# A change to a kernel

A Trainium2 kernel in raw Bass for eight cores. Each change is traced through the code before it is run; then its result is given, and at the end why.

## The inputs

From the reference program:

~~~python
D_MODEL = 1024
BATCH = 2
SEQ = 8192
DEPTH = 1
HEAD_DIM = 64
GRID_W = 64
NA_HEADS = 8
NA_KH_MAX = 8
NA_KW = 16
NA_QCB = NA_KW
NA_SPAN = 2 * NA_KW
SW_HEADS = 8
SW_KV_HEADS = 2
SW_WINDOW = 128
SW_BLOCK = 128
T5_BUCKETS = 32
T5_MAX_DIST = 128
FFN_HIDDEN = -(-8 * D_MODEL // (3 * 256)) * 256
A_W = NA_HEADS * HEAD_DIM
B_QW = SW_HEADS * HEAD_DIM
B_KVW = SW_KV_HEADS * HEAD_DIM
IN_WIDTHS = [A_W, A_W, A_W, B_QW, B_KVW, B_KVW, D_MODEL, D_MODEL]
IN_WIDTH = sum(IN_WIDTHS)
IN_SPLITS = list(np.cumsum(IN_WIDTHS)[:-1])
RMS_EPS = 1e-6
NEG_INF = -1e30
def setup_inputs(seed: int = 0) -> dict:
    key = jax.random.key(seed)
    ks = jax.random.split(key, 18)
    f32 = jnp.float32
    def w(k, shape, fan_in):
        return jax.random.normal(k, shape, f32) * fan_in ** -0.5
    def gain(k, shape):
        return 1.0 + 0.05 * jax.random.normal(k, shape, f32)
    return {
        "x": jax.random.normal(ks[0], (BATCH, SEQ, D_MODEL), f32),
        "norm_mix": gain(ks[1], (DEPTH, D_MODEL)),
        "w_in": w(ks[2], (DEPTH, D_MODEL, IN_WIDTH), D_MODEL),
        "q_norm_a": gain(ks[3], (DEPTH, HEAD_DIM)),
        "k_norm_a": gain(ks[4], (DEPTH, HEAD_DIM)),
        "rpb_a": 0.1 * jax.random.normal(ks[5], (DEPTH, 2 * NA_KH_MAX - 1, 2 * NA_KW - 1, NA_HEADS), f32),
        "q_norm_b": gain(ks[6], (DEPTH, HEAD_DIM)),
        "k_norm_b": gain(ks[7], (DEPTH, HEAD_DIM)),
        "sink_b": 1.0 + 0.5 * jax.random.normal(ks[8], (DEPTH, SW_HEADS), f32),
        "t5_table": 0.1 * jax.random.normal(ks[9], (T5_BUCKETS, SW_HEADS), f32),
        "w_branch_a": w(ks[10], (DEPTH, A_W, D_MODEL), A_W),
        "w_branch_b": w(ks[11], (DEPTH, B_QW, D_MODEL), B_QW),
        "w_out": w(ks[12], (DEPTH, D_MODEL, D_MODEL), D_MODEL),
        "norm_ffn": gain(ks[13], (DEPTH, D_MODEL)),
        "w_gate": w(ks[14], (DEPTH, D_MODEL, FFN_HIDDEN), D_MODEL),
        "w_up": w(ks[15], (DEPTH, D_MODEL, FFN_HIDDEN), D_MODEL),
        "w_down": w(ks[16], (DEPTH, FFN_HIDDEN, D_MODEL), FFN_HIDDEN),
    }
~~~

## The kernel

This version passes the check below. Parts that the changes do not touch are left out, as marked.

~~~python
import numpy as np
import concourse.bass as bass
import concourse.mybir as mybir
from concourse.bass_utils import run_bass_kernel_spmd
F32 = mybir.dt.float32
BF16 = mybir.dt.bfloat16
AF = mybir.ActivationFunctionType
ALU = mybir.AluOpType
AX = mybir.AxisListType
NCORES = 8
D = 1024
T = 8192
TOK = 2048
NT = 16
NE = 20
# ... lines 16 to 20 left out
MYBASE = 17920
SB_TOP = 229376
TOTAL = SB_TOP - MYBASE
_TILE_ORDER = np.arange(128).reshape(2, 8, 8).transpose(1, 0, 2).reshape(128)
def _t5_bucket(rel):
    half = 16
# ... lines 27 to 57 left out
def _build_tabB(t5):
# ... lines 59 to 61 left out
    for jb in range(3):
# ... lines 63 to 65 left out
        vals = np.where(ok[:, :, None], vals, np.float32(NEG))
        out[jb] = np.transpose(vals, (0, 2, 1))
    return np.ascontiguousarray(np.transpose(out, (1, 0, 2, 3)).reshape(128, 3 * 1024))
def build_program():
    nc = bass.Bass("TRN2", target_bir_lowering=False)
    PE, DVE, ACT, POOL, SP = nc.tensor, nc.vector, nc.scalar, nc.gpsimd, nc.sync
    def din(name, shape, dt=F32):
        return nc.dram_tensor(name, list(shape), dt, kind="ExternalInput").ap()
    xe = din("xe", [NE * 128, D])
    w_grp = {"vA": din("w_va", [128, 4096]), "kA": din("w_ka", [128, 4096]), "qA": din("w_qa", [128, 4096]),
# ... lines 76 to 87 stand in the diff
    w_y = din("w_y", [8, 128, 1024])
    w_out = din("w_out", [128, 8192])
    w_gu = din("w_gu", [NFC, 128, 2048])
    w_dn = din("w_dn", [NFC, 128, 1024])
# ... lines 92 to 94 left out
    def at(name, shape, dt, rel):
        nbytes = int(np.prod(shape[1:])) * (4 if dt == F32 else 2)
        assert rel % 32 == 0, (name, rel)
        assert rel + nbytes <= TOTAL, (name, rel, nbytes, TOTAL)
        return nc.alloc_sbuf_tensor_at(name, list(shape), dt, offset=MYBASE + rel)
# ... lines 100 to 104 left out
    tabBsb = at("tabBsb", [128, 3, 1024], BF16, 74848)
    ZA = 80992
# ... lines 107 to 129 stand in the diff
    grow = at("grow", [1, D], F32, Z1 + 20480)
# ... lines 131 to 137 stand in the diff
    ZS = ZQ + 16384
    sq = [at("sq%d" % i, [128, 16, 65], F32, ZS + 4160 * i) for i in range(2)]
    qn = [at("qn%d" % i, [128, 1024], BF16, ZS + 8320 + 2048 * i) for i in range(3)]
    TAIL = ZS + 16384
    ssq = [at("ssq%d" % i, [128, 16], F32, TAIL + 64 * i) for i in range(3)]
    rstd = [at("rstd%d" % i, [128, 16], F32, TAIL + 192 + 64 * i) for i in range(3)]
    identf = at("identf", [128, 128], F32, TAIL + 384)
    assert TAIL + 384 + 512 <= CB
    VA = [at("VA%d" % i, [128, 10, 520], BF16, Z1 + 10400 * i) for i in range(2)]
    PT = [at("PT%d" % i, [128, 4, 320], BF16, Z1 + 20800 + 2560 * i) for i in range(6)]
    PR = [at("PR%d" % i, [128, 768], BF16, Z1 + 36160 + 1536 * i) for i in range(3)]
# ... lines 149 to 179 left out
    sgb = [at("sgb%d" % i, [128, 512], F32, x) for i, x in enumerate([ZB + 16384, ZS + 10240])]
    x2t = [at("x2t%d" % i, [128, D], F32, ZX + 4096 * i) for i in range(2)]
    d_at = [ZF + 12288, ZQ + 8192] + [ZO + 2048 * i for i in range(8)] + [ZX + 8192 + 2048 * i for i in range(4)]
    d_at += [ZB + 2048 * i for i in range(6)] + [CB, CB + 2048]
    WD = [at("WD%d" % j, [128, D], BF16, d_at[j]) for j in range(NFC)]
    ps = nc.alloc_psum_tensor("ps", [128, 4096], F32)
    def bank(k, n=1):
        return ps[:, 512 * k:512 * (k + n)]
    def bankbf(k, n=1):
        return ps[:, 512 * k:512 * (k + n)].bitcast(BF16)
    def sem(name):
# ... lines 191 to 206 stand in the diff
    s_recA, s_nA, s_otA, s_oA = sem("recA"), sem("nA"), sem("otA"), sem("oA")
    s_wg = [sem("wg%d" % i) for i in range(4)]
    s_gmm, s_tanh, s_sig = sem("gmm"), sem("tanh"), sem("sig")
    s_gst = [sem("gst%d" % i) for i in range(3)]
    s_sB, s_expB, s_mulB, s_pvB = sem("sB"), sem("expB"), sem("mulB"), sem("pvB")
    s_denB, s_recB, s_nB, s_otB, s_oB = sem("denB"), sem("recB"), sem("nB"), sem("otB"), sem("oB")
    s_wy = [sem("wy%d" % i) for i in range(8)]
    s_wout = sem("wout")
    s_gl = [sem("gl%d" % i) for i in range(6)]
    s_xl2 = [sem("xl2_%d" % i) for i in range(4)]
    s_st2 = [sem("st2_%d" % i) for i in range(4)]
    s_ya, s_yb, s_t1, s_t2, s_yadd = sem("ya"), sem("yb"), sem("t1"), sem("t2"), sem("yadd")
    s_xmm, s_res, s_sq2, s_var2, s_rs2 = sem("xmm"), sem("res"), sem("sq2"), sem("var2"), sem("rs2")
    s_h2, s_h2tr, s_h2T = sem("h2"), sem("h2tr"), sem("h2T")
    s_wgu = [sem("wgu%d" % j) for j in range(11)]
    s_wd = [sem("wd%d" % j) for j in range(6)]
    s_gu, s_silu, s_u, s_dmm, s_fin = sem("gu"), sem("silu"), sem("u"), sem("dmm"), sem("fin")
    s_x2l = [sem("x2l%d" % i) for i in range(2)]
    s_ost = [sem("ost%d" % i) for i in range(2)]
    SPAN = [0, 8, 24, 32]
    CBS = (0, 3, 1, 2)
    VAR = [0, 1, 1, 2]
# ... lines 229 to 235 stand in the diff
        return hTh, (e if e < 2 else e - 16) * 128
# ... lines 237 to 245 stand in the diff
        return 10 * (j // 4) + 3 + 2 * (j % 4)
# ... lines 247 to 255 stand in the diff
        STEPS += [("X", x // 2, x % 2), ("Y", (10 + x) // 8, (10 + x) % 8)]
    STEPS += [("X", x // 2, x % 2) for x in range(22, 32)]
    H2_AT = {STEPS.index(("X", t, 1)) + 2: t for t in range(NT)}
    TR_AT = {STEPS.index(("X", t, 1)) + 4: t for t in range(NT)}
    def pe_program():
        def x_turn(e):
            if e == 0:
                PE.wait_ge(s_ident, 1)
            PE.wait_ge(s_hs, e + 1)
            if e > 0:
                PE.wait_ge(s_hT, e)
            pT = bankbf(0)
            for c in range(8):
                ins = PE.transpose(out=pT[:, c * 128:(c + 1) * 128], in_=hb[e % 4][:, c * 128:(c + 1) * 128],
                                   identity=ident[:])
            ins.then_inc(s_xtr, 1)
# ... lines 272 to 277 stand in the diff
            PE.wait_ge(s_hT, e + 1)
            if e == 0:
# ... lines 280 to 291 stand in the diff
                if e == 1:
                    PE.wait_ge(s_w["kvB"], 16)
                ins = project(e, "kvB", bank(bk + 1)[:, 0:256])
            ins.then_inc(s_proj, 1)
# ... lines 296 to 305 stand in the diff
            ins.then_inc(s_ttr, 1)
        def q_group(tt):
# ... lines 308 to 320 stand in the diff
            if tt == 0:
                PE.wait_ge(s_w["qB"], 32)
            project(tt + 2, "qB", bank(bk + 1)).then_inc(s_proj, 1)
        def scores_A(n):
            hh, cb, kt = unitsA[n]
            q0, q1 = quads(kt)
# ... lines 327 to 334 stand in the diff
            if n < 10:
                PE.wait_ge(s_turn, NE + 2 * q1 + 2)
            for pl in range(2):
                p = 2 * hh + pl
                for par in range(2):
                    hp = 64 * par
                    k0 = kt * 256 + 4 * SPAN[cb]
                    ins = PE.matmul(bank(b0 + par)[:, pl * nq:(pl + 1) * nq],
# ... lines 343 to 346 left out
        def values_A(j):
            n = pv_unit(j)
# ... lines 349 to 355 stand in the diff
            if j % 8 == 0:
                PE.wait_ge(s_va[(j // 8) % 2], 16 * (j // 16 + 1))
            for a, k in enumerate([2 * m + 1, 2 * m + 2, 2 * m, 2 * m + 3]):
# ... lines 359 to 362 left out
                for h in range(4):
                    hd = 4 * hh + 2 * (h % 2) + h // 2
                    ins = PE.matmul(bank(bk)[:, 65 * (hd % 4):65 * (hd % 4) + 65],
# ... lines 366 to 375 left out
            ins.then_inc(s_otA, 1)
        def gate(g):
# ... lines 378 to 387 stand in the diff
                ins = PE.matmul(bank(gate_bank(g)), lhsT=wgr[q % 4][:, c, :], rhs=hT[:, c, u * 512:(u + 1) * 512],
                                start=(c == 0), stop=(c == 7))
            ins.then_inc(s_gmm, 1)
        def scores_B(n):
# ... lines 392 to 397 left out
            for g in range(2):
                ins = PE.matmul(bank(b0 + g), lhsT=KBT[g * 64:(g + 1) * 64, (t + j) * 128:(t + j + 1) * 128],
                                rhs=QBT[g * 64:(g + 1) * 64, t], start=True, stop=True)
            ins.then_inc(s_sB, 1)
        def values_B(t):
# ... lines 403 to 409 stand in the diff
                n = 3 * t + j
                PE.wait_ge(s_mulB, n + 1)
                for h in range(8):
                    g = h // 4
                    ins = PE.matmul(bank(4 + g)[:, 65 * (h % 4):65 * (h % 4) + 65],
# ... lines 415 to 445 left out
        def output(t, half):
# ... lines 447 to 452 left out
            if x < 2:
                PE.wait_ge(s_tanh, 63 + x)
# ... lines 455 to 472 left out
        PE.wait_ge(s_gv, 16)
        for half in range(2):
            ins = PE.matmul(bank(1 + half), lhsT=onesrow[:], rhs=grow[:, half * 512:(half + 1) * 512],
                            start=True, stop=True)
        ins.then_inc(s_gbc, 1)
        x_turn(0)
        for e in range(LEAD):
# ... lines 480 to 489 stand in the diff
        for tt in range(NT):
            q_group(tt)
            turn(NE - 2 + tt)
        gate(0)
        gate(1)
        turn(NE + 14)
        gate(2)
        turn(NE + 15)
# ... lines 498 to 529 left out
        for u in range(4):
# ... lines 531 to 551 left out
            for i in range(4):
# ... lines 553 to 560 left out
                for c in range(2):
                    for j in range(NFC):
# ... lines 563 to 566 left out
                        ins = PE.matmul(bank(d0 + c), lhsT=uT[j][:, i * 128:(i + 1) * 128],
                                        rhs=WD[j][:, c * 512:(c + 1) * 512], start=(j == 0), stop=(j == NFC - 1))
                ins.then_inc(s_dmm, 1)
# ... lines 570 to 577 stand in the diff
            dst, c0 = hT_of(e)
            DVE.wait_ge(s_xtr, e + 1)
            DVE.tensor_copy(out=dst[:, :, c0:c0 + 128],
                            in_=bankbf(0).rearrange("p (a t) -> p a t", a=8)).then_inc(s_hT, 1)
        def reduce(m):
            nh = width(m) // 64
            DVE.wait_ge(s_sq, m + 1)
            if m >= 3:
                DVE.wait_ge(s_rstd, m - 2)
            DVE.tensor_reduce(out=ssq[m % 3][:, 0:nh], in_=sq[m % 2][:, 0:nh, :], axis=AX.X,
                              op=ALU.add).then_inc(s_red, 1)
        def normalize(m):
            w, nh, s = width(m), width(m) // 64, m % 3
            DVE.wait_ge(s_rstd, m + 1)
            if m >= 3:
                DVE.wait_ge(s_ttr, m - 2)
            DVE.tensor_tensor(
                out=qn[s][:, 0:w].rearrange("p (h d) -> p h d", d=64),
                in0=bank(proj_bank(m), 2)[:, 0:w].rearrange("p (h d) -> p h d", d=64),
                in1=rstd[s][:, 0:nh].unsqueeze(2).to_broadcast([128, nh, 64]), op=ALU.mult).then_inc(s_qn, 1)
        def weigh_A(n):
# ... lines 599 to 602 left out
            if n == 0:
                DVE.wait_ge(s_tab, 7)
# ... lines 605 to 618 left out
        def divide_A(j):
# ... lines 620 to 626 left out
            DVE.tensor_tensor(out=ot[i][:].rearrange("p (h d) -> p h d", d=64), in0=ov[:, :, 0:64],
                              in1=rdenA[i][:].unsqueeze(2).to_broadcast([128, 4, 64]),
                              op=ALU.mult).then_inc(s_nA, 1)
        def weigh_B(n):
            t, j = n // 3, n % 3
            DVE.wait_ge(s_expB, n + 1)
            if n == 0:
                DVE.wait_ge(s_tab, 10)
            if n >= 6:
                DVE.wait_ge(s_pvB, n // 3 - 1)
            DVE.tensor_tensor(out=PTb[n % 6][:], in0=PRb[n % 2][:], in1=tabBsb[:, j, :],
                              op=ALU.mult).then_inc(s_mulB, 1)
        def divide_B(t):
# ... lines 640 to 650 left out
            DVE.tensor_tensor(
                out=otb[t % 2][:].rearrange("p (r g d) -> p g r d", r=4, g=2), in0=ov[:, :, :, 0:64],
                in1=rdenB[:].rearrange("p (b h) -> p b h", b=2).unsqueeze(3).to_broadcast([128, 2, 4, 64]),
                op=ALU.mult).then_inc(s_nB, 1)
        def combine(k):
# ... lines 656 to 662 left out
            DVE.tensor_tensor(out=t1s[k % 2][:], in0=bank(k % 2), in1=gl[k % 6][:, 0:512],
                              op=ALU.mult).then_inc(s_t1, 1)
            DVE.wait_ge(s_yb, k + 1)
            DVE.tensor_tensor(out=t2s[k % 2][:], in0=bank(2 + k % 2), in1=gl[k % 6][:, 512:1024],
                              op=ALU.mult).then_inc(s_t2, 1)
        def residual(t, half):
            DVE.wait_ge(s_xmm, 2 * t + half + 1)
            if half == 0:
                DVE.wait_ge(s_xl2[t % 4], 16 * (t // 4 + 1))
            v = xt2[t % 4][:, half * 512:(half + 1) * 512]
            DVE.tensor_tensor(out=v, in0=bank(6 + half), in1=v, op=ALU.add).then_inc(s_res, 1)
        def h2_scale(t):
            DVE.wait_ge(s_rs2, t + 1)
            if t == 0:
                DVE.wait_ge(s_gv, 32)
            if t >= 2:
                DVE.wait_ge(s_h2tr, t - 1)
            DVE.scalar_tensor_tensor(out=h2b[t % 2][:], in0=xt2[t % 4][:], scalar=rs2[:, t:t + 1], in1=gvec[:],
# ... lines 681 to 717 stand in the diff
                divide_A(j)
        divide_A(31)
# ... lines 720 to 724 left out
        for i, (kind, a, b) in enumerate(STEPS):
# ... lines 726 to 734 left out
        for u in range(4):
            for j in range(NFC):
# ... lines 737 to 740 left out
                DVE.tensor_tensor(out=uT[j][:], in0=bank(2 * s + 1), in1=sgb[s][:], op=ALU.mult).then_inc(s_u, 1)
            for i in range(4):
# ... lines 743 to 745 left out
                DVE.tensor_tensor(out=x2t[tile % 2][:], in0=bank(4 + 2 * (i % 2), 2), in1=x2t[tile % 2][:],
                                  op=ALU.add).then_inc(s_fin, 1)
    def act_program():
        def x_square(e):
            ACT.wait_ge(s_xld[e % 8], 16 * (e // 8 + 1))
            if e >= 4:
                ACT.wait_ge(s_xtr, e - 3)
# ... lines 753 to 763 stand in the diff
            ACT.wait_ge(s_proj, m + 1)
            if m == 0:
                ACT.wait_ge(s_ones, 2)
            if width(m) == 640:
                ACT.activation(out=VB[:, m - 1, :, 0:64],
                               in_=bank(proj_bank(m) + 1)[:, 128:256].rearrange("p (h d) -> p h d", d=64),
                               func=AF.Copy).then_inc(s_vb, 1)
            if m >= 2:
                ACT.wait_ge(s_red, m - 1)
            ACT.activation(out=sq[m % 2][:, 0:nh, 0:64],
                           in_=bank(proj_bank(m), 2)[:, 0:w].rearrange("p (h d) -> p h d", d=64),
                           func=AF.Square).then_inc(s_sq, 1)
        def turned(m):
            pT = bankbf(turn_bank(m))
            ACT.wait_ge(s_ttr, m + 1)
            if m < NE:
                ins = ACT.activation(out=KAv[:, :, m // 2, :, m % 2, :],
                                     in_=pT[:, 0:512].rearrange("p (a b c) -> p a b c", b=8, c=16), func=AF.Copy)
                if width(m) == 640:
                    ins = ACT.activation(out=KBT[:, (m - 1) * 128:m * 128], in_=pT[:, 512:640], func=AF.Copy)
# ... lines 784 to 790 stand in the diff
                                         func=AF.Copy, scale=sc[:, 0:1])
            ins.then_inc(s_turn, 1)
        def exp_A(n):
# ... lines 794 to 798 left out
            ACT.activation(out=PR[n % 3][:, 0:4 * nq].rearrange("p (b x) -> p b x", b=2),
                           in_=bank(2 * (n % 2), 2).rearrange("p (b x) -> p b x", b=2)[:, :, 0:2 * nq],
                           func=AF.Exp).then_inc(s_expA, 1)
        def out_A(j):
# ... lines 803 to 805 left out
            ACT.activation(out=QAT[:, 4 * m:4 * m + 4, 2 * hh:2 * hh + 2, 32 * cb:32 * cb + 32].rearrange("p t a x -> p a t x"),
                           in_=bankbf(4 + j % 2)[:, 528:784].rearrange("p (a t x) -> p a t x", a=2, x=32),
                           func=AF.Copy).then_inc(s_oA, 1)
        def gate_tanh(g):
# ... lines 810 to 812 left out
            ACT.activation(out=th[g % 3][:], in_=bank(gate_bank(g)), func=AF.Tanh, scale=0.5).then_inc(s_tanh, 1)
        def exp_B(n):
# ... lines 815 to 818 left out
            ACT.activation(out=PRb[n % 2][:], in_=bank(b0, 2), func=AF.Exp).then_inc(s_expB, 1)
        def out_B(t):
            ACT.wait_ge(s_otB, t + 1)
            ACT.activation(
# ... lines 823 to 825 left out
                func=AF.Copy).then_inc(s_oB, 1)
# ... lines 827 to 834 left out
        def h2_copy(t):
            ACT.wait_ge(s_h2tr, t + 1)
            ACT.activation(out=hT[:, :, t * 128:(t + 1) * 128],
# ... lines 838 to 845 stand in the diff
                v = tabAsb[:, (k - 1) * HS:k * HS]
                ACT.activation(out=v, in_=v, func=AF.Exp).then_inc(s_tab, 1)
            else:
                if k == 7:
# ... lines 850 to 871 stand in the diff
            turned(NE - 2 + tt)
            if 1 <= tt <= 10:
                table_step(tt - 1)
        gate_tanh(0)
        gate_tanh(1)
        turned(NE + 14)
# ... lines 878 to 885 stand in the diff
                out_A(j)
# ... lines 887 to 906 left out
        for u in range(4):
            for j in range(NFC):
# ... lines 909 to 914 left out
                ACT.activation(out=sgb[s][:], in_=bank(2 * s), func=AF.Silu).then_inc(s_silu, 1)
    def pool_program():
# ... lines 917 to 924 stand in the diff
                               op0=ALU.mult, op1=ALU.add).then_inc(s_var, 1)
            POOL.wait_ge(s_var, e + 1)
# ... lines 927 to 938 stand in the diff
            POOL.wait_ge(s_red, m + 1)
            if m >= 3:
                POOL.wait_ge(s_qn, m - 2)
            POOL.tensor_tensor(out=rstd[s][:, 0:nh], in0=ssq[s][:, 0:nh], in1=mhalf[:, 0:nh],
                               op=ALU.pow).then_inc(s_rstd, 1)
# ... lines 944 to 947 left out
        def gate_sig(g):
# ... lines 949 to 951 left out
            POOL.wait_ge(s_tanh, g + 1)
            if g >= 3:
                POOL.wait_ge(s_gst[g % 3], 16 * (g // 3))
            POOL.tensor_scalar(out=sg[g % 3][:], in0=th[g % 3][:], scalar1=0.5, scalar2=0.5,
                               op0=ALU.mult, op1=ALU.add).then_inc(s_sig, 1)
# ... lines 957 to 966 left out
        def x2_rstd(t):
            POOL.wait_ge(s_sq2, t + 1)
            POOL.tensor_scalar(out=rs2[:, t:t + 1], in0=ssq2[:, t:t + 1], scalar1=1.0 / D, scalar2=EPS,
                               op0=ALU.mult, op1=ALU.add).then_inc(s_var2, 1)
# ... lines 971 to 975 left out
        POOL.wait_ge(s_setp, 1)
# ... lines 977 to 1002 stand in the diff
            if e == 12:
# ... lines 1004 to 1011 stand in the diff
            rsqrt(NE + tt)
        for g in range(3):
            gate_sig(g)
        for n in range(NA):
            for g in GATE_AT[n]:
                gate_sig(g)
            if n == 8:
                POOL.wait_ge(s_turn, 36)
# ... lines 1020 to 1025 left out
        POOL.dma_start(out=Wout[:].rearrange("p c n -> p (c n)"), in_=w_out).then_inc(s_wout, 16)
# ... lines 1027 to 1060 left out
    def sp_program():
        def x_load(e):
            if e >= 4:
                SP.wait_ge(s_hs, max(e - 5, 1))
            SP.dma_start(out=xt[e % 8][:], in_=xe[e * 128:(e + 1) * 128, :]).then_inc(s_xld[e % 8], 16)
        def v_store(e):
            SP.wait_ge(s_vev, e + 1)
# ... lines 1068 to 1074 stand in the diff
                SP.wait_ge(s_pvA, 8 * (k - 1))
            SP.dma_start(
                out=VA[k % 2][:], in_=vscr.rearrange("k b h c x -> k (b h c) x")[:, c0:c0 + 128].rearrange(
                    "k n x -> n k x")).then_inc(s_va[k % 2], 16)
        def gate_store(g):
            q, u = g // 4, g % 4
            SP.wait_ge(s_sig, g + 1)
            SP.dma_start(out=gts[u, q // 2][:, (q % 2) * 512:(q % 2) * 512 + 512],
                         in_=sg[g % 3][:]).then_inc(s_gst[g % 3], 16)
        def gate_load(k):
            u, c = k // 8, k % 8
            if k >= 6:
                SP.wait_ge(s_t2, k - 5)
            for g in (8 * c + u, 8 * c + 4 + u):
                SP.wait_ge(s_gst[g % 3], 16 * (g // 3 + 1))
            SP.dma_start(out=gl[k % 6][:], in_=gts[u, c]).then_inc(s_gl[k % 6], 16)
        def x2_load(t):
            if t >= 4:
                SP.wait_ge(s_st2[t % 4], 16 * (t // 4))
                SP.wait_ge(s_h2, t - 3)
            SP.dma_start(out=xt2[t % 4][:], in_=xe[(t + 2) * 128:(t + 3) * 128, :]).then_inc(s_xl2[t % 4], 16)
        def x2_store(t):
            SP.wait_ge(s_res, 2 * t + 2)
            SP.dma_start(out=out[t * 128:(t + 1) * 128, :], in_=xt2[t % 4][:]).then_inc(s_st2[t % 4], 16)
        def x2t_load(tile):
            if tile < 2:
                SP.wait_ge(s_st2[tile], 64)
                SP.wait_ge(s_h2, 16)
            else:
                SP.wait_ge(s_ost[tile % 2], 16 * (tile // 2))
# ... lines 1105 to 1131 stand in the diff
            gate_store(g)
        for n in range(NA):
# ... lines 1134 to 1140 left out
        SP.wait_ge(s_hs, NE)
        SP.dma_start(out=gvec[:], in_=gffn.partition_broadcast(128)).then_inc(s_gv, 16)
        SP.wait_ge(s_oA, 32)
# ... lines 1144 to 1160 left out
        for tile in range(NT):
            SP.wait_ge(s_fin, tile + 1)
            SP.dma_start(out=out[tile * 128:(tile + 1) * 128, :], in_=x2t[tile % 2][:]).then_inc(s_ost[tile % 2], 16)
            if tile + 2 < NT:
                x2t_load(tile + 2)
        SP.wait_ge(s_ost[0], 128)
        SP.wait_ge(s_ost[1], 128)
# ... lines 1168 to 1176 left out
def _host_inputs(x, norm_mix, w_in, q_norm_a, k_norm_a, rpb_a, q_norm_b, k_norm_b, sink_b, t5_table,
# ... lines 1178 to 1185 left out
    wba = f(w_branch_a[0]).reshape(4, 128, 8, 128).transpose(2, 1, 0, 3)
    wbb = f(w_branch_b[0]).reshape(2, 4, 64, 8, 128).transpose(3, 0, 2, 1, 4).reshape(8, 128, 4, 128)
    wg = f(w_gate[0]).reshape(8, 128, NFC, 128).transpose(2, 1, 0, 3)
    wu = f(w_up[0]).reshape(8, 128, NFC, 128).transpose(2, 1, 0, 3)
    shared = {
        "w_va": cols(1024, 1536), "w_ka": cols(512, 1024), "w_qa": cols(0, 512),
        "w_qb": f(qb).reshape(128, 4096), "w_kvb": cols(2048, 2304),
        "w_gt": f(gt).reshape(16, 128, 1024),
        "w_y": f(np.stack([wba, wbb], axis=2)).reshape(8, 128, 1024),
        "w_out": f(f(w_out[0]).reshape(8, 128, D).transpose(1, 0, 2)).reshape(128, 8 * D),
# ... lines 1196 to 1204 stand in the diff
    tabAs = [_build_tabA(rpb, s) for s in range(4)]
    in_maps = []
# ... lines 1207 to 1222 stand in the diff
def kernel(**inputs):
    if "nc" not in _CACHE:
# ... lines 1225 to 1228 left out
    outp = np.empty((2, T, D), dtype=np.float32)
    for c in range(NCORES):
        b, s = c // 4, c % 4
        o = np.empty((NT, 128, D), dtype=np.float32)
# ... lines 1233 to 1235 left out
~~~

## The check

Each version is built for the chip and then run in the instruction-level simulator with its race detector on. The run must end, and the outputs must be finite and agree with the reference within bounds. A version can fail by a data race, a semaphore race, a deadlock, NaN or inf, wrong values, a read of memory that it has not written, or a refusal by the build. The simulator fills memory that was never written with NaN and refuses most reads of bytes that still belong to an earlier tile.

## Change 1, to the kernel above

~~~diff
--- before.py
+++ after.py
@@ -76,12 +76,7 @@
              "qB": din("w_qb", [128, 4096]), "kvB": din("w_kvb", [128, 2048])}
     gmix = din("gmix", [1, D])
     gffn = din("gffn", [1, D])
-    qna = din("qna", [64, 1])
-    kna = din("kna", [64, 1])
-    qnb = din("qnb", [64, 1])
-    knb = din("knb", [64, 1])
-    sink = din("sink", [1, 8])
-    vmask = din("vmask", [128, NE])
+    consts = din("consts", [128, 32])
     tabA = din("tabA", [128, 6 * HS])
     tabB = din("tabB", [128, 3 * 1024])
     w_gt = din("w_gt", [16, 128, 1024])
@@ -107,23 +102,23 @@
     tabAsb = at("tabAsb", [128, 6 * HS], BF16, ZA)
     KAT = at("KAT", [128, 4, NE * 128], BF16, ZA + 15360)
     Z1 = ZA + 35840
-    CB = TOTAL - 5088
+    CB = TOTAL - 5216
     gvec = at("gvec", [128, D], F32, CB)
     ident = at("ident", [128, 128], BF16, CB + 4096)
     SM = CB + 4096 + 256
     qsA = at("qsA", [128, 1], F32, SM)
     qsB = at("qsB", [128, 1], F32, SM + 32)
-    gtmp = at("gtmp", [128, 4], F32, SM + 64)
     sinkexp = at("sinkexp", [128, 8], F32, SM + 96)
     mhalf = at("mhalf", [128, 16], F32, SM + 128)
     ssqx = at("ssqx", [128, NE], F32, SM + 192)
     rsx = at("rsx", [128, NE], F32, SM + 288)
     ssq2 = at("ssq2", [128, NT], F32, SM + 384)
     rs2 = at("rs2", [128, NT], F32, SM + 448)
-    vms = at("vms", [128, NE], F32, SM + 512)
+    cst = at("cst", [128, 32], F32, SM + 704)
+    vms = cst[:, 12:32]
     rdenA = [at("rdenA%d" % i, [128, 4], F32, SM + 608 + 32 * i) for i in range(2)]
     rdenB = at("rdenB", [128, 8], F32, SM + 672)
-    assert SM + 704 <= TOTAL
+    assert SM + 832 <= TOTAL
     Wsb = {"vA": at("WvA", [128, 8, 512], BF16, Z1), "kA": at("WkA", [128, 8, 512], BF16, Z1 + 8192),
            "kvB": at("WkvB", [128, 8, 256], BF16, Z1 + 16384)}
     xt = [at("xt%d" % i, [128, D], F32, 4096 * i) for i in range(8)]
@@ -131,7 +126,9 @@
     onesrow = at("onesrow", [1, 128], F32, Z1 + 24576)
     hTh = at("hTh", [128, 8, 512], BF16, Z1 + 36864)
     hb = [at("hb%d" % i, [128, D], BF16, Z1 + 25600 + 2048 * i) for i in range(4)]
-    vst = [at("vst%d" % i, [128, 8, 65], BF16, Z1 + 51200 + 1056 * i) for i in range(3)]
+    NV = 5
+    vst = [at("vst%d" % i, [128, 8, 65], BF16, Z1 + (51200 + 1056 * i if i < 3 else 33792 + 1056 * (i - 3)))
+           for i in range(NV)]
     ZQ = Z1 + 54368
     Wsb["qA"] = at("WqA", [128, 8, 512], BF16, ZQ)
     Wsb["qB"] = at("WqB", [128, 8, 512], BF16, ZQ + 8192)
@@ -191,16 +188,16 @@
         return nc.alloc_semaphore(name)
     s_setp, s_ident, s_ones = sem("setp"), sem("ident"), sem("ones")
     s_xld = [sem("xld%d" % i) for i in range(8)]
-    s_gv, s_vms, s_small = sem("gv"), sem("vms"), sem("small")
-    s_gbc, s_gvec = sem("gbc"), sem("gvec")
+    s_gv, s_cst, s_gbc = sem("gv"), sem("cst"), sem("gbc")
     s_w = {k: sem("w_" + k) for k in w_grp}
+    s_vA2 = sem("w_vA2")
     s_tabA, s_tabB = sem("tabA"), sem("tabB")
     s_stat, s_var, s_rsx, s_hs = sem("stat"), sem("var"), sem("rsx"), sem("hs")
     s_xtr, s_hT = sem("xtr"), sem("hT")
-    s_vmm, s_vev, s_vone, s_vone2 = sem("vmm"), sem("vev"), sem("vone"), sem("vone2")
-    s_vst = [sem("vst%d" % i) for i in range(3)]
+    s_vmm, s_vev, s_vone, s_scale = sem("vmm"), sem("vev"), sem("vone"), sem("scale")
+    s_vst = [sem("vst%d" % i) for i in range(NV)]
     s_proj, s_vb, s_sq, s_red = sem("proj"), sem("vb"), sem("sq"), sem("red")
-    s_rstd, s_qn, s_ttr, s_turn, s_qs = sem("rstd"), sem("qn"), sem("ttr"), sem("turn"), sem("qs")
+    s_rstd, s_qn, s_ttr, s_turn = sem("rstd"), sem("qn"), sem("ttr"), sem("turn")
     s_tab, s_zero = sem("tab"), sem("zero")
     s_va = [sem("va%d" % i) for i in range(2)]
     s_sA, s_expA, s_mulA, s_pvA = sem("sA"), sem("expA"), sem("mulA"), sem("pvA")
@@ -229,7 +226,7 @@
     NA, NB, NGATE = 80, 48, 64
     unitsA = [(hh, cb, kt) for cb in CBS for hh in range(2) for kt in range(10)]
     KAv = KAT[:].rearrange("p a (k b x c) -> p a k b x c", b=8, x=2, c=16)
-    VONES = (0, 1, 2, 3, 4, 18, 19)
+    VONES = (0, 1, 5, 6, 18, 19)
     def hT_of(e):
         if 2 <= e <= 17:
             return hT, (e - 2) * 128
@@ -237,9 +234,9 @@
     def width(m):
         return 1024 if m >= NE else 640 if 1 <= m <= 18 else 512
     def proj_bank(m):
-        return 2 * ((m - NE) % 3) if m >= NE else 1 + 2 * (m % 2)
+        return (3, 1, 6)[(m - NE) % 3] if m >= NE else 0 if m == 19 else 1 + 2 * (m % 2)
     def turn_bank(m):
-        return 6 + (m - NE) % 2 if m >= NE else 6
+        return 5 * ((m - NE) % 2) if m >= NE else 5
     def quads(kt):
         return max(kt - 2, 0), min(kt, 7)
     def pv_unit(j):
@@ -247,9 +244,14 @@
     PV_AT = {n: [j for j in range(32) if pv_unit(j) + 2 == n] for n in range(NA)}
     OT_AT = {n: [j for j in range(32) if pv_unit(j) + 4 == n] for n in range(NA)}
     GATE_AT = {n: range(3 + 29 * n // NA, 3 + 29 * (n + 1) // NA) for n in range(NA)}
-    LEAD = 3
+    LEAD = 5
+    FRONT = {}
+    for e in range(NE):
+        if e % 4 != 3:
+            FRONT[e] = LEAD + len(FRONT)
+    assert len(FRONT) == NE - LEAD and all(e <= FRONT[e] for e in FRONT)
     def gate_bank(g):
-        return 2 + g if g < 3 else 6 + g % 2
+        return 1 + g if g < 2 else 6 + g % 2
     GATE_B = {n: range(33 + 31 * n // NB, 33 + 31 * (n + 1) // NB) for n in range(NB)}
     STEPS = [("Y", 0, c) for c in range(8)] + [("Y", 1, 0), ("Y", 1, 1)]
     for x in range(22):
@@ -272,6 +274,8 @@
         def project(e, group, pb):
             src, c0 = hT_of(e)
             for c in range(8):
+                if e == 0 and group == "vA" and c == 4:
+                    PE.wait_ge(s_vA2, 16)
                 ins = PE.matmul(pb, lhsT=src[:, c, c0:c0 + 128], rhs=Wsb[group][:, c, :], start=(c == 0), stop=(c == 7))
             return ins
         def v_group(e):
@@ -280,12 +284,14 @@
                 PE.wait_ge(s_w["vA"], 16)
             if e >= 2:
                 PE.wait_ge(s_vev, e - 1)
-            project(e, "vA", bank(5 + 2 * (e % 2))).then_inc(s_vmm, 1)
+            project(e, "vA", bank(6 + e % 2)).then_inc(s_vmm, 1)
         def k_group(e):
             bk = proj_bank(e)
             if e == 0:
                 PE.wait_ge(s_w["kA"], 16)
-            if e >= 2:
+            if e == 19:
+                PE.wait_ge(s_hT, NE)
+            elif e >= 2:
                 PE.wait_ge(s_qn, e - 1)
             ins = project(e, "kA", bank(bk))
             if width(e) == 640:
@@ -296,10 +302,10 @@
         def turn(m):
             pT = bankbf(turn_bank(m))
             PE.wait_ge(s_qn, m + 1)
-            if m == NE + 1:
-                PE.wait_ge(s_vev, NE)
-            elif m > 0:
-                PE.wait_ge(s_turn, m if m <= NE else m - 1)
+            if 0 < m < NE:
+                PE.wait_ge(s_turn, m)
+            elif m > NE:
+                PE.wait_ge(s_turn, m - 1)
             for c in range(width(m) // 128):
                 ins = PE.transpose(out=pT[:, c * 128:(c + 1) * 128], in_=qn[m % 3][:, c * 128:(c + 1) * 128],
                                    identity=ident[:])
@@ -308,13 +314,12 @@
             bk = proj_bank(NE + tt)
             if tt == 0:
                 PE.wait_ge(s_hT, NE)
-                PE.wait_ge(s_qn, 19)
+                PE.wait_ge(s_qn, 18)
                 PE.wait_ge(s_w["qA"], 32)
             elif tt == 1:
-                PE.wait_ge(s_qn, 20)
+                PE.wait_ge(s_qn, 19)
             elif tt == 2:
-                PE.wait_ge(s_qn, 20)
-                PE.wait_ge(s_vev, 19)
+                PE.wait_ge(s_vev, NE)
             else:
                 PE.wait_ge(s_qn, NE + tt - 2)
             project(tt + 2, "qA", bank(bk))
@@ -327,8 +332,10 @@
             nq = 64 * (q1 - q0 + 1)
             b0 = 2 * (n % 2)
             if n == 0:
+                PE.wait_ge(s_turn, 35)
+                PE.wait_ge(s_tanh, 1)
+            elif n == 1:
                 PE.wait_ge(s_qn, 36)
-            elif n == 1:
                 PE.wait_ge(s_tanh, 2)
             else:
                 PE.wait_ge(s_expA, n - 1)
@@ -349,7 +356,7 @@
             hh, cb, kt = unitsA[n]
             m, base, bk = j % 4, n - kt, 4 + j % 2
             if j < 2:
-                PE.wait_ge(s_tanh, 3)
+                PE.wait_ge(s_turn, 36)
                 PE.wait_ge(s_zero, 1)
             else:
                 PE.wait_ge(s_oA, j - 1)
@@ -378,10 +385,8 @@
             q, u = g // 4, g % 4
             if u == 0:
                 PE.wait_ge(s_wg[q % 4], 16 * (q // 4 + 1))
-            if g < 3:
-                PE.wait_ge(s_qn, 35 if g == 2 else 34)
-            elif g < 5:
-                PE.wait_ge(s_turn, 36 if g == 3 else 35)
+            if g < 4:
+                PE.wait_ge(s_qn, 35 if g >= 2 else 34)
             else:
                 PE.wait_ge(s_tanh, g - 1)
             for c in range(8):
@@ -403,7 +408,7 @@
             if t == 0:
                 PE.wait_ge(s_oA, 32)
                 PE.wait_ge(s_vb, 18)
-                PE.wait_ge(s_vone2, 1)
+                PE.wait_ge(s_scale, 2)
             else:
                 PE.wait_ge(s_oB, t)
             for j in range(3):
@@ -480,10 +485,10 @@
             x_turn(e + 1)
             v_group(e)
         for e in range(NE):
-            if e + LEAD + 1 < NE:
-                x_turn(e + LEAD + 1)
-            if e + LEAD < NE:
-                v_group(e + LEAD)
+            if e in FRONT:
+                if FRONT[e] + 1 < NE:
+                    x_turn(FRONT[e] + 1)
+                v_group(FRONT[e])
             if e >= 2:
                 turn(e - 2)
             k_group(e)
@@ -570,8 +575,6 @@
     def dve_program():
         def h_scale(e):
             DVE.wait_ge(s_rsx, e + 1)
-            if e == 0:
-                DVE.wait_ge(s_gvec, 2)
             DVE.scalar_tensor_tensor(out=hb[e % 4][:], in0=xt[e % 8][:], scalar=rsx[:, e:e + 1], in1=gvec[:],
                                      op0=ALU.mult, op1=ALU.mult).then_inc(s_hs, 1)
         def h_copy(e):
@@ -681,37 +684,43 @@
                                      op0=ALU.mult, op1=ALU.mult).then_inc(s_h2, 1)
         DVE.wait_ge(s_setp, 2)
         DVE.tensor_copy(out=ident[:], in_=identf[:]).then_inc(s_ident, 1)
+        DVE.wait_ge(s_gbc, 1)
+        DVE.tensor_copy(out=gvec[:], in_=bank(1, 2))
         h_scale(0)
         for e in range(LEAD + 1):
             h_copy(e)
             h_scale(e + 1)
         for e in range(NE):
-            if e + LEAD + 2 < NE:
-                h_scale(e + LEAD + 2)
-            if e + LEAD + 1 < NE:
-                h_copy(e + LEAD + 1)
+            if e in FRONT:
+                if FRONT[e] + 2 < NE:
+                    h_scale(FRONT[e] + 2)
+                if FRONT[e] + 1 < NE:
+                    h_copy(FRONT[e] + 1)
             if e >= 1:
                 normalize(e - 1)
             reduce(e)
             if e == 1:
-                DVE.wait_ge(s_small, 144)
-                DVE.scalar_tensor_tensor(out=qsA[:], in0=gtmp[:, 0:1], scalar=8.0, in1=gtmp[:, 1:2],
+                DVE.wait_ge(s_cst, 16)
+                DVE.scalar_tensor_tensor(out=qsA[:], in0=cst[:, 0:1], scalar=8.0, in1=cst[:, 1:2],
                                          op0=ALU.mult, op1=ALU.mult)
-                DVE.scalar_tensor_tensor(out=qsB[:], in0=gtmp[:, 2:3], scalar=8.0, in1=gtmp[:, 3:4],
-                                         op0=ALU.mult, op1=ALU.mult).then_inc(s_qs, 1)
-                DVE.wait_ge(s_vms, 16)
+                DVE.scalar_tensor_tensor(out=qsB[:], in0=cst[:, 2:3], scalar=8.0, in1=cst[:, 3:4],
+                                         op0=ALU.mult, op1=ALU.mult).then_inc(s_scale, 1)
                 DVE.tensor_copy(out=VB[:, :, :, 64:65],
                                 in_=vms[:, 1:19].unsqueeze(2).unsqueeze(3).to_broadcast([128, 18, 2, 1])
-                                ).then_inc(s_vone2, 1)
+                                ).then_inc(s_scale, 1)
         for tt in range(NT):
             reduce(NE + tt)
             normalize(NE - 1 + tt)
+            if tt == 2:
+                DVE.wait_ge(s_proj, NE)
+                for i in (3, 4):
+                    DVE.wait_ge(s_vst[i], 16 * len(range(i, NE, NV)))
+            if 2 <= tt < 8:
+                DVE.memset(PT[tt - 2][:, :, 0:64], 0.0)
+                ins = DVE.memset(PT[tt - 2][:, :, 256:320], 0.0)
+                if tt == 7:
+                    ins.then_inc(s_zero, 1)
         normalize(NE + 15)
-        DVE.wait_ge(s_proj, NE)
-        for i in range(6):
-            DVE.memset(PT[i][:, :, 0:64], 0.0)
-            ins = DVE.memset(PT[i][:, :, 256:320], 0.0)
-        ins.then_inc(s_zero, 1)
         for n in range(NA):
             weigh_A(n)
             for j in PV_AT[n]:
@@ -753,11 +762,11 @@
             ACT.activation(out=hb[e % 4][:], in_=xt[e % 8][:], func=AF.Square,
                            accum_out=ssqx[:, e:e + 1]).then_inc(s_stat, 1)
         def v_copy(e):
-            i = e % 3
+            i = e % NV
             ACT.wait_ge(s_vmm, e + 1)
-            if e >= 3:
-                ACT.wait_ge(s_vst[i], 16 * (e // 3))
-            ACT.activation(out=vst[i][:, :, 0:64], in_=bank(5 + 2 * (e % 2)).rearrange("p (h d) -> p h d", d=64),
+            if e >= NV:
+                ACT.wait_ge(s_vst[i], 16 * (e // NV))
+            ACT.activation(out=vst[i][:, :, 0:64], in_=bank(6 + e % 2).rearrange("p (h d) -> p h d", d=64),
                            func=AF.Copy).then_inc(s_vev, 1)
         def square(m):
             w, nh = width(m), width(m) // 64
@@ -784,7 +793,7 @@
             else:
                 tt = m - NE
                 if tt == 0:
-                    ACT.wait_ge(s_qs, 1)
+                    ACT.wait_ge(s_scale, 1)
                 for dst, sc, c0 in ((QAT, qsA, 0), (QBT, qsB, 512)):
                     ins = ACT.activation(out=dst[:, tt],
                                          in_=pT[:, c0:c0 + 512].rearrange("p (a t) -> p a t", t=128),
@@ -838,8 +847,8 @@
                            in_=bankbf(4 + t % 2).rearrange("p (a t) -> p a t", a=8), func=AF.Copy).then_inc(s_h2T, 1)
         def table_step(k):
             if k == 0:
-                ACT.wait_ge(s_small, 144)
-                ACT.activation(out=sinkexp[:], in_=sinkexp[:], func=AF.Exp).then_inc(s_tab, 1)
+                ACT.wait_ge(s_cst, 16)
+                ACT.activation(out=sinkexp[:], in_=cst[:, 4:12], func=AF.Exp).then_inc(s_tab, 1)
             elif k < 7:
                 if k == 1:
                     ACT.wait_ge(s_tabA, 16)
@@ -850,22 +859,18 @@
                     ACT.wait_ge(s_tabB, 16)
                 v = tabBsb[:, k - 7, :]
                 ACT.activation(out=v, in_=v, func=AF.Exp).then_inc(s_tab, 1)
-        ACT.wait_ge(s_gbc, 1)
-        for half in range(2):
-            ACT.activation(out=gvec[:, half * 512:(half + 1) * 512], in_=bank(1 + half),
-                           func=AF.Copy).then_inc(s_gvec, 1)
         for e in range(4):
             x_square(e)
         for e in range(LEAD):
             v_copy(e)
             x_square(e + 4)
         for e in range(NE):
-            if e + LEAD < NE:
-                v_copy(e + LEAD)
+            if e in FRONT:
+                v_copy(FRONT[e])
             if e >= 2:
                 turned(e - 2)
-            if e + LEAD + 4 < NE:
-                x_square(e + LEAD + 4)
+            if e in FRONT and FRONT[e] + 4 < NE:
+                x_square(FRONT[e] + 4)
             square(e)
         for tt in range(NT):
             square(NE + tt)
@@ -878,8 +883,8 @@
         gate_tanh(2)
         turned(NE + 15)
         ACT.wait_ge(s_hT, NE)
-        for i in range(3):
-            ACT.wait_ge(s_vst[i], 16 * len(range(i, NE, 3)))
+        for i in range(NV):
+            ACT.wait_ge(s_vst[i], 16 * len(range(i, NE, NV)))
         for n in range(NA):
             exp_A(n)
             for j in OT_AT[n]:
@@ -917,8 +922,8 @@
         def load_w(k, part=0, parts=1):
             n = 8 // parts
             src = w_grp[k].rearrange("p (c n) -> p c n", c=8)
-            POOL.dma_start(out=Wsb[k][:, part * n:(part + 1) * n, :],
-                           in_=src[:, part * n:(part + 1) * n, :]).then_inc(s_w[k], 16)
+            POOL.dma_start(out=Wsb[k][:, part * n:(part + 1) * n, :], in_=src[:, part * n:(part + 1) * n, :]
+                           ).then_inc(s_vA2 if k == "vA" and part == 1 else s_w[k], 16)
         def x_rstd(e):
             POOL.wait_ge(s_stat, e + 1)
             POOL.tensor_scalar(out=rsx[:, e:e + 1], in0=ssqx[:, e:e + 1], scalar1=1.0 / D, scalar2=EPS,
@@ -927,12 +932,12 @@
             POOL.tensor_tensor(out=rsx[:, e:e + 1], in0=rsx[:, e:e + 1], in1=mhalf[:, 0:1],
                                op=ALU.pow).then_inc(s_rsx, 1)
         def v_ones(e):
-            if e >= 3:
-                POOL.wait_ge(s_vst[e % 3], 16 * (e // 3))
+            if e >= NV:
+                POOL.wait_ge(s_vst[e % NV], 16 * (e // NV))
             if e == 0:
-                POOL.wait_ge(s_vms, 16)
-                POOL.wait_ge(s_ones, 5)
-            POOL.tensor_copy(out=vst[e % 3][:, :, 64:65],
+                POOL.wait_ge(s_cst, 16)
+                POOL.wait_ge(s_ones, 2 + NV)
+            POOL.tensor_copy(out=vst[e % NV][:, :, 64:65],
                              in_=vms[:, e:e + 1].unsqueeze(1).to_broadcast([128, 8, 1])).then_inc(s_vone, 1)
         def rsqrt(m):
             nh, s = width(m) // 64, m % 3
@@ -977,26 +982,27 @@
         POOL.affine_select(out=identf[:], in_=identf[:], pattern=[[-1, 128]], compare_op=ALU.not_equal, fill=1.0,
                            base=0, channel_multiplier=1).then_inc(s_setp, 1)
         POOL.memset(mhalf[:], -0.5).then_inc(s_setp, 2)
-        load_w("vA")
+        load_w("vA", 0, 2)
+        load_w("vA", 1, 2)
+        load_w("kA")
+        load_w("kvB")
         for i in range(2):
             POOL.memset(sq[i][:, :, 64:65], 64.0 * EPS).then_inc(s_ones, 1)
-        for i in range(3):
+        for i in range(NV):
             POOL.memset(vst[i][:, :, 64:65], 1.0).then_inc(s_ones, 1)
         POOL.wait_ge(s_setp, 4)
-        x_rstd(0)
-        x_rstd(1)
-        load_w("kA")
-        x_rstd(2)
-        x_rstd(3)
-        load_w("kvB")
+        for e in range(4):
+            x_rstd(e)
         for e in range(LEAD):
-            v_ones(e)
+            if e in VONES:
+                v_ones(e)
             x_rstd(e + 4)
         for e in range(NE):
-            if e + LEAD + 4 < NE:
-                x_rstd(e + LEAD + 4)
-            if e + LEAD in VONES:
-                v_ones(e + LEAD)
+            if e in FRONT:
+                if FRONT[e] + 4 < NE:
+                    x_rstd(FRONT[e] + 4)
+                if FRONT[e] in VONES:
+                    v_ones(FRONT[e])
             rsqrt(e)
             if 2 <= e < 10 and e % 2 == 0:
                 load_w("qA" if e < 6 else "qB", (e // 2 - 1) % 2, 2)
@@ -1004,8 +1010,8 @@
                 POOL.dma_start(out=tabAsb[:], in_=tabA).then_inc(s_tabA, 16)
                 POOL.dma_start(out=tabBsb[:].rearrange("p a b -> p (a b)"), in_=tabB).then_inc(s_tabB, 16)
         POOL.wait_ge(s_proj, NE)
-        for i in range(3):
-            POOL.wait_ge(s_vst[i], 16 * len(range(i, NE, 3)))
+        for i in range(NV):
+            POOL.wait_ge(s_vst[i], 16 * len(range(i, NE, NV)))
         for q in range(3):
             load_wg(q)
         for tt in range(NT):
@@ -1068,7 +1074,7 @@
             if e in VONES:
                 SP.wait_ge(s_vone, VONES.index(e) + 1)
             SP.dma_start(out=vscr[e // 2, :, e % 2],
-                         in_=vst[e % 3][:].rearrange("p h d -> p (h d)")).then_inc(s_vst[e % 3], 16)
+                         in_=vst[e % NV][:].rearrange("p h d -> p (h d)")).then_inc(s_vst[e % NV], 16)
         def va_load(k):
             c0 = 4 * SPAN[CBS[k]]
             if k >= 2:
@@ -1105,27 +1111,22 @@
             SP.dma_start(out=x2t[tile % 2][:], in_=out[tile * 128:(tile + 1) * 128, :]).then_inc(s_x2l[tile % 2], 16)
         x_load(0)
         SP.dma_start(out=grow[:], in_=gmix).then_inc(s_gv, 16)
+        SP.dma_start(out=cst[:], in_=consts).then_inc(s_cst, 16)
         x_load(1)
-        SP.dma_start(out=vms[:], in_=vmask).then_inc(s_vms, 16)
-        x_load(2)
-        x_load(3)
-        for k, src in enumerate([qna, kna, qnb, knb]):
-            SP.dma_start(out=gtmp[0:64, k:k + 1], in_=src).then_inc(s_small, 16)
-            SP.dma_start(out=gtmp[64:128, k:k + 1], in_=src).then_inc(s_small, 16)
-        SP.dma_start(out=sinkexp[:], in_=sink.partition_broadcast(128)).then_inc(s_small, 16)
-        for e in range(4, 8):
+        SP.wait_ge(s_w["vA"], 16)
+        for e in range(2, 8):
             x_load(e)
         for e in range(LEAD):
             v_store(e)
             x_load(e + 8)
         for e in range(NE):
-            if e + LEAD < NE:
-                v_store(e + LEAD)
-            if e + LEAD + 8 < NE:
-                x_load(e + LEAD + 8)
+            if e in FRONT:
+                v_store(FRONT[e])
+                if FRONT[e] + 8 < NE:
+                    x_load(FRONT[e] + 8)
         SP.wait_ge(s_proj, NE)
-        for i in range(3):
-            SP.wait_ge(s_vst[i], 16 * len(range(i, NE, 3)))
+        for i in range(NV):
+            SP.wait_ge(s_vst[i], 16 * len(range(i, NE, NV)))
         va_load(0)
         va_load(1)
         for g in range(3):
@@ -1196,9 +1197,6 @@
         "w_gu": f(np.stack([wg, wu], axis=2)).reshape(NFC, 128, 2048),
         "w_dn": f(w_down[0]).reshape(NFC, 128, D),
         "gmix": f(norm_mix[0]).reshape(1, D), "gffn": f(norm_ffn[0]).reshape(1, D),
-        "qna": f(q_norm_a[0]).reshape(64, 1), "kna": f(k_norm_a[0]).reshape(64, 1),
-        "qnb": f(q_norm_b[0]).reshape(64, 1), "knb": f(k_norm_b[0]).reshape(64, 1),
-        "sink": f(sink_b[0]).reshape(1, 8),
         "tabB": _build_tabB(f(t5_table)),
     }
     rpb = f(rpb_a[0])
@@ -1207,16 +1205,19 @@
     for c in range(NCORES):
         b, s = c // 4, c % 4
         xe = np.zeros((NE * 128, D), dtype=np.float32)
-        valid = np.zeros((128, NE), dtype=np.float32)
+        consts = np.zeros((128, 32), dtype=np.float32)
+        for i, a in enumerate((q_norm_a, k_norm_a, q_norm_b, k_norm_b)):
+            consts[:, i] = np.tile(f(a[0]).reshape(64), 2)
+        consts[:, 4:12] = f(sink_b[0]).reshape(1, 8)
         for e in range(NE):
             r0 = 32 * s - 4 + 2 * e
             if r0 < 0 or r0 >= 128:
                 continue
             xe[e * 128:(e + 1) * 128] = x[b, r0 * 64:r0 * 64 + 128][_TILE_ORDER]
-            valid[:, e] = 1.0
+            consts[:, 12 + e] = 1.0
         m = dict(shared)
         m["xe"] = xe
-        m["vmask"] = valid
+        m["consts"] = consts
         m["tabA"] = tabAs[s]
         in_maps.append(m)
     return in_maps
~~~

### Trace

1. Inventory, in diff order.
- Inputs: six small tensors become `consts` [128,32].
- Layout: `CB` drops 128 bytes; `gtmp` goes, `cst` at SM+704, `vms = cst[:, 12:32]`.
- `vst` has 5 slots, two of them at Z1+33792.
- Semaphores: `s_cst`, `s_vA2`, `s_scale` come; `s_gvec`, `s_vms`, `s_small`, `s_qs`, `s_vone2` go.
- `VONES`, `proj_bank`, `turn_bank`, `gate_bank`, `LEAD=5`, `FRONT` change.
- PE: waits for the half weight, banks 6/7 for v, new waits in k, q, turn, scores, values, gate.
- DVE: `gvec` copy moves here from ACT; PT memsets move into the q loop.
- ACT, POOL, SP: ring of 5, `FRONT` schedule, early `load_w`, a wait before `x_load(2)`.
- Host: `consts` is packed.

2. Space. TOTAL = 211456, so CB = 206240 = 32·6445. ZA = 80992 gives Z1 = 116832, ZQ = 171200, ZS = 187584, TAIL = 203968; TAIL+896 = 204864 ≤ CB. SM = CB+4352 and SM+832 = CB+5184 ≤ CB+5216. `rdenB` ends at SM+704, where `cst` begins. Both asserts hold. Buffers declared in the omitted lines are not judged.

3. New `vst` slots. `hb` ends at Z1+25600+8192 = Z1+33792, exactly where slot 3 starts; slot 4 ends at Z1+35888, below `hTh` at Z1+36864. They do overlap PT[5] (Z1+33600 to 36160). Its memset comes at tt=7, after DVE waited at tt=2 for `s_vst[3]` and `s_vst[4]` ≥ 64 (tiles 3,8,13,18 and 4,9,14,19). PT[0..4] cover `grow`, `onesrow` and `hb`; all those PE reads precede `k_group(19)`, whose completion is in `DVE.wait_ge(s_proj, NE)`.

4. Ones column. Does `v_store(2)` see slot 2's memset, since 2 left `VONES`? `v_store(0)` on the same SP queue waited for `s_vone` 1, and POOL gave that only after `s_ones` ≥ 2+5 = 7. The memset is therefore done. Slots 0 and 1 are masked by tiles 0 and 1 and restored by 5 and 6, after `s_vst` ≥ 16; tiles 18 and 19 use slots 3 and 4 last. Store index for tile 5 is 2, wait 3, matching the third `v_ones`.

5. `FRONT`. Keys 0,1,2,4,5,6,...,18 are 15 in number and map to 5..19. At e=0: PE `x_turn(6)`, `v_group(5)`, `k_group(0)`; DVE `h_scale(7)`, `h_copy(6)`; POOL `x_rstd(9)`; ACT `v_copy(5)`, `x_square(9)`. `x_load(12)`, ending the SP lead loop, needs `s_hs` 7, and DVE's lead loop reaches `h_scale(6)`. `x_load(13)` needs 8, given by `h_scale(7)`, whose rstd came from POOL's lead loop (4..8). Middle, e=9: `FRONT` 12, `x_load` 20 is excluded. Last, e=18: `v_group(19)`; `h_copy(19)` was at e=17. No cycle turns up.

6. Split weight. Part 0 of vA raises `s_w["vA"]`, part 1 `s_vA2`; tile 0 waits for the latter at c=4, the first chunk of the second half. qA and qB still reach 32. `SP.wait_ge(s_w["vA"], 16)` depends only on POOL's first DMA, which needs nothing from SP.

7. PSUM in the front. Transposes use bank 0, v 6/7, k 1-2 or 3-4, turns 5. `k_group(19)` takes bank 0 after `s_hT` 20, the last `h_copy`. `q_group(0)` takes 3-4, last used by m=17: `s_qn` 18. `q_group(1)` takes 1-2 from m=18: `s_qn` 19. `q_group(2)` takes 6-7: `s_vev` 20. `turn(20)` takes bank 0 after `s_qn` 21, covering m=19. `turn(21)` takes bank 5 after `s_turn` 20. `turn(22)` reuses bank 0 after `s_turn` 21. All owners are drained.

8. PSUM leaving the front. Gates 0 and 1 use banks 1 and 2, last held by tt=13, normalised at `s_qn` 34. Gates 2 and 3 use 6 and 7, held by tt=14: `s_qn` 35. Gate 4 waits for `s_tanh` 3, covering gate 2's read of bank 6. `scores_A(0)` writes 0-1: `s_turn` 35 drains `turn(34)` in bank 0, `s_tanh` 1 drains bank 1. `scores_A(1)` writes 2-3: `s_qn` 36 and `s_tanh` 2. `values_A` in 4 and 5 waits for `s_turn` 36, which covers `turn(35)` in bank 5 and tt=15's bank 4. Clean.

9. Constants. Columns 0..3 tile the 64 gains twice, 4..11 hold the sink on every row, 12..31 the valid flags. DVE, ACT and POOL each wait for `s_cst` 16 before reading. `s_scale` is 1 after qsB and 2 after VB's ones; ACT wants 1, `values_B` wants 2.

10. `gvec`. Before, ACT wrote it with `.then_inc(s_gvec, 1)` and DVE waited for 2. Now DVE runs
`DVE.wait_ge(s_gbc, 1)`
`DVE.tensor_copy(out=gvec[:], in_=bank(1, 2))`
and next `h_scale(0)`: `DVE.wait_ge(s_rsx, e + 1)` then `scalar_tensor_tensor(... in1=gvec[:] ...)`. The copy increments nothing. Does any wait on the second instruction imply that the copy completed? `s_rsx` 1 comes from POOL's pow, fed by `s_stat` from ACT's `x_square(0)`, fed by the load of xt. None of that chain includes DVE's copy or `s_gbc`. No other DVE engine instruction lies between.

11. Could DVE's own order close it? The queue is FIFO, but the Trainium skill's VectorE page states that the DRAIN does not make a same-engine read-after-write safe: with no semaphore between consecutive ops, the tail of the tile just written was read stale, and one intervening op or a semaphore removes it. Here neither exists; a wait on `s_rsx` is no wait on the writer. The kernel elsewhere guards this very pattern: POOL waits for `s_var` between its two `rsx` ops and `s_setp` before `affine_select`. If the rsx value is already present, the 1024-column write of `gvec` and its read are unordered. Later `h_scale` calls stand behind `h_copy(0)`'s wait for `s_xtr` 1, which PE gives only after `s_hs` 1 from `h_scale(0)`, later than the copy on DVE.

12. The copy's PSUM reads: `k_group(0)` writes bank 1 only after `s_hT` 1, from `h_copy(0)`, later on the same FIFO engine and thus behind the copy's reads. That side closes.

13. Weighing. Schedule, banks, ring and constants trace through. The one open place is the unsynchronised DVE write and read of `gvec` at tile 0, met at the very start. The detector is expected to report that pair as a data race. The remaining chance of passing is that the simulator counts DVE program order as enough.

Verdict before the run: it fails with a data race (chance of passing: 24 in 100).

### Result

The version failed with a data race.

~~~text
RaceCondition: Single-core race (core 0)
READ(gvec_51) without proper synchronization with prior op WRITE(gvec_51) which is DVE instruction #2, but this READ is only synchronized with DVE instructions through #0.
Prior Instruction I-7064 : DVE TensorCopy out=[dt.float32@gvec_51_set:[[1024, 128], [1, 1024]]] in=[dt.float32@ps_set+512:[[4096, 128], [1, 1024]]] 
Current Instruction I-7066 : DVE TensorScalarPtr out=[dt.bfloat16@hb0_79_set:[[1024, 128], [1, 1024]]] in=[dt.float32@xt0_68_set:[[1024, 128], [1, 1024]], dt.float32@rsx_58_set:[[20, 128], [1, 1]], dt.float32@gvec_51_set:[[1024, 128], [1, 1024]]] op0=AluOpType.mult reverse0=False op1=AluOpType.mult reverse1=False apply_transpose=False is_tensor_scalar_addr=False is_scalar_tensor_tensor=True is_tensor_tensor_scan=False negate_second_output=False  update:S[hs]++1
~~~

## Trying a fix

Steps 10 and 11 of the trace found this fault: the write of `gvec_51` is `DVE.tensor_copy(out=gvec[:], in_=bank(1, 2))`, DVE #2, I-7064; the read is `h_scale(0)`, I-7066, synchronized only through #0. The copy must signal completion and DVE must wait for that signal before `h_scale(0)`.

~~~diff
--- before.py
+++ after.py
@@ -686,5 +686,6 @@
         DVE.tensor_copy(out=ident[:], in_=identf[:]).then_inc(s_ident, 1)
         DVE.wait_ge(s_gbc, 1)
-        DVE.tensor_copy(out=gvec[:], in_=bank(1, 2))
+        DVE.tensor_copy(out=gvec[:], in_=bank(1, 2)).then_inc(s_ident, 1)
+        DVE.wait_ge(s_ident, 2)
         h_scale(0)
         for e in range(LEAD + 1):
~~~

The copy raises `s_ident` from 1 to 2, and the wait for 2 orders its write before every `h_scale`. The printed PE wait for 1 stays safe, because the second increment follows the counted one on DVE. No semaphore or byte is added, and the copy depends only on `s_gbc`, so no cycle arises. The remaining risk is a second fault, hidden by this early stop, in the new ring, banks or left-out lines. Chance of passing: 85 in 100.

The patched version passed the check.

The run confirms that the added `s_ident` count and wait order the `gvec` pair, and it shows no second fault; the patched version was not run on a chip. The patch cures the fault and gives up no part of the change; DVE now holds before `h_scale(0)` until the copy completes, which the read needs anyway. "depends only on `s_gbc`" is inexact: `DVE.wait_ge(s_setp, 2)` also stands ahead of the copy on DVE.

## Why change 1 failed

The deciding rule is on the Trainium skill's VectorE page: the DRAIN does not make a same-engine read-after-write safe. Before the change, ACT's two copies raised `s_gvec` and `h_scale(0)` waited for 2. The page measured stale reads on trn2, so a chip may read stale columns of `gvec` when `s_rsx` is already up; this kernel was not run on a chip.

The trace in hindsight. The forecast was right. Step 10 found the pair and step 11 applied the rule; the result settles the doubt in step 13 whether DVE program order would count.

Step 3 is inexact in saying that `PT[0..4]` cover `grow` and `hb`: the first 320 bytes of `grow` lie below `PT[0]`, and `hb[3]` ends at Z1 + 33792, so its last 192 bytes lie under `PT[5]`, whose memset comes after the same `s_proj` wait. Recounted: Z1 = 80992 + 35840 = 116832, TAIL = 203968, CB = 206240, 15 `FRONT` keys mapping to 5..19, `s_ones` 2 + 5 = 7; all agree.

Step 2 leaves buffers in omitted lines unjudged. Step 12 rests on FIFO order for the PSUM reads of `bank(1, 2)`. In the patched version the wait for `s_ident` 2 stands before `h_scale(0)`, and `h_copy(0)` follows it on DVE, so `s_hT` 1 also comes after the copy's completion by a semaphore.

To carry over. When a producer moves onto its consumer's engine and its semaphore is removed, check that the consumer still waits on an increment carried by that producer, or on one that comes only after the producer has completed, or that an explicit drain stands between the two; on VectorE, queue order alone does not make the read after the write safe.
